# Weight slot storage in SBUF and the save and reload of the split mixer weights through DRAM

A Trainium2 kernel in raw Bass, reviewed for correctness before it was run.

## The reference

~~~python
import math
import jax, jax.numpy as jnp
from jax import lax
import numpy as np
D_MODEL = 1024
BATCH = 1
SEQ = 2048
DEPTH = 1
CHUNK = 64
PLE_DIM = 256
CONV_DIM = 512
CONV_WIDTH = 31
N_HEADS = 8
N_KV_HEADS = 2
HEAD_DIM = 64
ATTN_DIM = N_HEADS * HEAD_DIM
KV_DIM = N_KV_HEADS * HEAD_DIM
GROUP = N_HEADS // N_KV_HEADS
WINDOW = 128
WINDOW_CHUNKS = WINDOW // CHUNK
ROPE_THETA = 10000.0
D_FF = 2816
FFN_CONV_WIDTH = 3
N_BRANCHES = 2
EPS = 1e-6
IN_DIM = 2 * CONV_DIM + ATTN_DIM + 2 * KV_DIM + N_BRANCHES * D_MODEL
kernel_name = "hybrid_conformer_swa_sink_gated_block"
def rms_norm(x, g):
    xf = x.astype(jnp.float32)
    y = xf * lax.rsqrt(jnp.mean(xf * xf, axis=-1, keepdims=True) + EPS)
    return (y * g.astype(jnp.float32)).astype(x.dtype)
def layer_norm(x, g, b):
    xf = x.astype(jnp.float32)
    mu = jnp.mean(xf, axis=-1, keepdims=True)
    var = jnp.mean(jnp.square(xf - mu), axis=-1, keepdims=True)
    y = (xf - mu) * lax.rsqrt(var + EPS)
    return (y * g.astype(jnp.float32) + b.astype(jnp.float32)).astype(x.dtype)
def causal_depthwise_conv(x, w, b):
    K, C = w.shape
    y = lax.conv_general_dilated(
        x, w[:, None, :].astype(x.dtype), window_strides=(1,), padding=[(K - 1, 0)],
        dimension_numbers=('NWC', 'WIO', 'NWC'), feature_group_count=C)
    return y + b.astype(x.dtype)
def apply_rope(t, positions):
    half = HEAD_DIM // 2
    inv_freq = ROPE_THETA ** (-jnp.arange(half, dtype=jnp.float32) / half)
    ang = positions.astype(jnp.float32)[..., None] * inv_freq
    cos = jnp.cos(ang)[:, :, None, :]
    sin = jnp.sin(ang)[:, :, None, :]
    tf = t.astype(jnp.float32)
    t1, t2 = tf[..., :half], tf[..., half:]
    return jnp.concatenate([t1 * cos - t2 * sin, t2 * cos + t1 * sin], axis=-1).astype(t.dtype)
def sliding_window_sink_attention(q, k, v, sinks):
    B, S = q.shape[0], q.shape[1]
    nc = S // CHUNK
    qc = q.reshape(B, nc, CHUNK, N_KV_HEADS, GROUP, HEAD_DIM)
    kc = k.reshape(B, nc, CHUNK, N_KV_HEADS, HEAD_DIM)
    vc = v.reshape(B, nc, CHUNK, N_KV_HEADS, HEAD_DIM)
    def band(t):
        pad = jnp.zeros_like(t[:, :WINDOW_CHUNKS - 1])
        tp = jnp.concatenate([pad, t], axis=1)
        return jnp.concatenate([tp[:, j:j + nc] for j in range(WINDOW_CHUNKS)], axis=2)
    kb, vb = band(kc), band(vc)
    scale = HEAD_DIM ** -0.5
    scores = jnp.einsum('bnqhgd,bnkhd->bnhgqk', qc, kb,
                        preferred_element_type=jnp.float32) * scale
    key_chunk = (jnp.arange(nc)[:, None] - (WINDOW_CHUNKS - 1)
                 + jnp.arange(WINDOW)[None, :] // CHUNK)
    valid = (key_chunk >= 0)[None, :, None, None, None, :]
    scores = jnp.where(valid, scores, -jnp.inf)
    sink = sinks.astype(jnp.float32).reshape(1, 1, N_KV_HEADS, GROUP, 1, 1)
    m = jnp.maximum(jnp.max(scores, axis=-1, keepdims=True), sink)
    pr = jnp.exp(scores - m)
    denom = jnp.sum(pr, axis=-1, keepdims=True) + jnp.exp(sink - m)
    pr = (pr / denom).astype(v.dtype)
    out = jnp.einsum('bnhgqk,bnkhd->bnqhgd', pr, vb)
    return out.reshape(B, S, ATTN_DIM)
def _normal(k, shape, scale):
    return jax.random.normal(k, shape, jnp.float32) * scale
def setup_inputs(seed: int = 0) -> dict:
    key = jax.random.key(seed)
    ks = jax.random.split(key, 24)
    L, D = DEPTH, D_MODEL
    gain = lambda k, n: 1.0 + _normal(k, (L, n), 0.05)
    return {
        "x": _normal(ks[0], (BATCH, SEQ, D), 1.0),
        "p": _normal(ks[1], (DEPTH, BATCH, SEQ, PLE_DIM), 1.0),
        "positions": (jnp.arange(SEQ, dtype=jnp.int32)[None, :]
                      + jax.random.randint(ks[2], (BATCH, 1), 0, 1024, dtype=jnp.int32)),
        "g_pre_mix": gain(ks[3], D),
        "w_in": _normal(ks[4], (L, D, IN_DIM), D ** -0.5),
        "conv_dw_w": _normal(ks[5], (L, CONV_WIDTH, CONV_DIM), CONV_WIDTH ** -0.5),
        "conv_dw_b": _normal(ks[6], (L, CONV_DIM), 0.02),
        "conv_ln_g": gain(ks[7], CONV_DIM),
        "conv_ln_b": _normal(ks[8], (L, CONV_DIM), 0.02),
        "w_conv_out": _normal(ks[9], (L, CONV_DIM, D), CONV_DIM ** -0.5),
        "attn_sinks": _normal(ks[10], (L, N_HEADS), 1.0),
        "w_attn_out": _normal(ks[11], (L, ATTN_DIM, D), ATTN_DIM ** -0.5),
        "w_out": _normal(ks[12], (L, D, D), D ** -0.5),
        "g_post_mix": gain(ks[13], D),
        "g_pre_ffn": gain(ks[14], D),
        "w_up": _normal(ks[15], (L, D, 2 * D_FF), D ** -0.5),
        "ffn_dw_w": _normal(ks[16], (L, FFN_CONV_WIDTH, D_FF), FFN_CONV_WIDTH ** -0.5),
        "ffn_dw_b": _normal(ks[17], (L, D_FF), 0.02),
        "w_down": _normal(ks[18], (L, D_FF, D), D_FF ** -0.5),
        "g_post_ffn": gain(ks[19], D),
        "w_ple": _normal(ks[20], (L, PLE_DIM, D), PLE_DIM ** -0.5),
        "w_ple_gate": _normal(ks[21], (L, D, D), D ** -0.5),
    }
def reference(x, p, positions, g_pre_mix, w_in, conv_dw_w, conv_dw_b, conv_ln_g, conv_ln_b,
              w_conv_out, attn_sinks, w_attn_out, w_out, g_post_mix, g_pre_ffn, w_up,
              ffn_dw_w, ffn_dw_b, w_down, g_post_ffn, w_ple, w_ple_gate):
    B, S, D = x.shape
    h = x
    split_at = [2 * CONV_DIM, 2 * CONV_DIM + ATTN_DIM, 2 * CONV_DIM + ATTN_DIM + KV_DIM,
                2 * CONV_DIM + ATTN_DIM + 2 * KV_DIM]
    for i in range(DEPTH):
        u = rms_norm(h, g_pre_mix[i])
        z = u @ w_in[i]
        z_glu, q, k, v, z_gate = jnp.split(z, split_at, axis=-1)
        a, b = jnp.split(z_glu, 2, axis=-1)
        c = a * jax.nn.sigmoid(b)
        c = causal_depthwise_conv(c, conv_dw_w[i], conv_dw_b[i])
        c = jax.nn.silu(layer_norm(c, conv_ln_g[i], conv_ln_b[i]))
        y_conv = c @ w_conv_out[i]
        q = apply_rope(q.reshape(B, S, N_HEADS, HEAD_DIM), positions)
        k = apply_rope(k.reshape(B, S, N_KV_HEADS, HEAD_DIM), positions)
        v = v.reshape(B, S, N_KV_HEADS, HEAD_DIM)
        y_attn = sliding_window_sink_attention(q, k, v, attn_sinks[i]) @ w_attn_out[i]
        gates = jax.nn.sigmoid(z_gate).reshape(B, S, N_BRANCHES, D)
        y = gates[:, :, 0, :] * y_conv + gates[:, :, 1, :] * y_attn
        h = h + rms_norm(y @ w_out[i], g_post_mix[i])
        u = rms_norm(h, g_pre_ffn[i])
        gate, val = jnp.split(u @ w_up[i], 2, axis=-1)
        gate = causal_depthwise_conv(gate, ffn_dw_w[i], ffn_dw_b[i])
        f = (jax.nn.gelu(gate, approximate=True) * val) @ w_down[i]
        h = h + rms_norm(f, g_post_ffn[i])
        h = h + (p[i] @ w_ple[i]) * jax.nn.sigmoid(h @ w_ple_gate[i])
    return h
_drawn_inputs = setup_inputs
def setup_inputs(seed=0):
    import zlib
    import numpy as np
    out = dict(_drawn_inputs(seed))
    spreads = {}
    factors = {'conv_ln_b': 3.695, 'attn_sinks': 8.0, 'ffn_dw_b': 5.066}
    for name, (base, spread) in spreads.items():
        noise = np.random.default_rng([zlib.crc32(name.encode()), seed]).standard_normal(out[name].shape)
        drawn = base * np.exp(spread * noise) if base else spread * noise
        out[name] = __import__('jax').numpy.asarray(drawn.astype(out[name].dtype))
    for name, factor in factors.items():
        out[name] = (out[name] * factor).astype(out[name].dtype)
    return out
~~~

## The kernel before

This version passed the check below.

Parts that the change does not touch are left out, as marked.

~~~python
from contextlib import ExitStack
import numpy as np
import concourse.bass as bass
from concourse import mybir
F32 = mybir.dt.float32
F32R = mybir.dt.float32r
I32 = mybir.dt.int32
ALU = mybir.AluOpType
ACT = mybir.ActivationFunctionType
AX = mybir.AxisListType
ds = bass.ds
P = 128
D = 1024
SEQ = 2048
T = 512
CHUNKS = SEQ // T
TT = T // P
KD_ = D // P
CONV = 512
NC = CONV // P
TAPS = 31
HALO = TAPS - 1
HEADS = 8
HD = 64
PAIRS = HEADS // 2
CH = 64
SUB = T // CH
FF = 2816
NF = FF // P
FB = (0, 4, 10, 16, NF)
GROUPS = len(FB) - 1
PLE = 256
NP = PLE // P
EPS = 1e-6
SCALE = HD ** -0.5
SLOTS = 3
H4 = KD_ // 2
PRODUCTS = 7
B_GLU = 0
B_QKV = B_GLU + 2 * NC
B_GA = B_QKV + PAIRS + 2
B_MRG = B_GA + KD_
B_WO = B_MRG + 2 * KD_
B_WP = B_WO + KD_
B_PG = B_WP + NP * KD_ // 8
B_DN = B_PG + KD_
NB = B_DN + GROUPS * KD_
B_UP = NB
UPS = NF * PRODUCTS // 2
GB_BLOCK = [B_MRG + i for i in (0, 1, 3, 5, 8, 9, 12, 13)]
AT_BLOCK = [B_MRG + i for i in (2, 6, 10, 14)]
CV_BLOCK = [B_MRG + i for i in (4, 7, 11, 15)]
MERGE_ORDER = [b for i in range(4) for b in (GB_BLOCK[2 * i], GB_BLOCK[2 * i + 1], AT_BLOCK[i])] + CV_BLOCK
EARLY = 1
EARLY_TILES = 4
def ple_first_tile(c):
    return EARLY_TILES if c == EARLY else 0
def projected(a):
    return [(c, j) for c in (a, a + 1) for j in range(ple_first_tile(c), KD_)]
def block_order():
    order = [(EARLY, B_WP)]
    for c in range(CHUNKS):
        order += [(c, b) for b in range(B_GLU, B_MRG)]
        order += [(c, b) for b in MERGE_ORDER]
        order += [(c, b) for b in range(B_WO, B_WP)]
    for a in range(0, CHUNKS, 2):
        order += [(a, B_UP + i) for i in range(UPS)]
        order += [(c, B_WP + j // 4) for c, j in projected(a) if j % 4 == 0]
        order += [(a, B_DN + i) for i in range((GROUPS - 1) * KD_)]
        order += [(c, B_DN + (GROUPS - 1) * KD_ + j) for c in (a, a + 1) for j in range(KD_)]
        order += [(c, B_PG + j) for c in (a, a + 1) for j in range(KD_)]
    return order
ORDER = block_order()
PLACE = {cb: n for n, cb in enumerate(ORDER)}
assert len(PLACE) == len(ORDER)
SPLIT = []
KEPT = []
LOADED = []
STORED = []
_loads, _stores = [0] * SLOTS, [0] * SLOTS
_count = 0
for _n, (_c, _b) in enumerate(ORDER):
    _split = _b >= B_WP or _c == 0
    _kept = _b < B_WP and _c == 0
    _count += _split
    SPLIT.append(_count if _split else 0)
    KEPT.append(_kept)
    _loads[_n % SLOTS] += 16 if _split and _b < B_UP else 32
    _stores[_n % SLOTS] += 32 if _kept else 0
    LOADED.append(_loads[_n % SLOTS])
    STORED.append(_stores[_n % SLOTS])
def block_tiles(b):
    if B_DN <= b < B_UP:
        q = (b - B_DN) // KD_
        return FB[q + 1] - FB[q]
    return 8
SUM_PLACE = {1: 3, 2: 0, 4: 2, 5: 1}
RAW_PLACE = {0: 0, 3: 1, 6: 3}
SUM_STEPS = NF * H4
SUM_AT_BLOCK = [n for n, (c, b) in enumerate(ORDER) if 1 <= c and B_GLU + 4 <= b < B_WO]
assert len(SUM_AT_BLOCK) > SUM_STEPS
def comb_order(a):
    return (3, 2, 0, 1, 6, 4, 5) if a else (0, 3, 1, 2, 6, 4, 5)
COLS = {}
def _col(name, n):
    COLS[name] = sum(w for _, w in COLS.values()), n
for _name, _n in (("g_pre_mix", KD_), ("conv_w", NC * TAPS), ("conv_b", NC), ("ln_g", NC), ("ln_b", NC),
                  ("g_post_mix", KD_), ("g_pre_ffn", KD_), ("ffn_w", NF * 3), ("ffn_b", NF), ("g_post_ffn", KD_),
                  ("sinks", 2 * PAIRS), ("inv_freq", 1), ("sin_sign", 1), ("half_pi", 1), ("eps", 1)):
    _col(_name, _n)
NCOL = sum(w for _, w in COLS.values())
X, LN, POST, PRE, PF = range(5)
def norm_order():
    order = [(X, 0), (LN, 0)]
    for c in range(CHUNKS):
        if c + 1 < CHUNKS:
            order.append((X, c + 1))
        order += [(POST, c), (PRE, c)]
        if c + 1 < CHUNKS:
            order.append((LN, c + 1))
    return order + [(PF, c) for c in range(CHUNKS)]
SUM_AT = {key: n for n, key in enumerate(norm_order())}
def summed_in_parts(key):
    return key != (X, 0)
def rounded_with_root(key):
    return summed_in_parts(key) and key[0] != LN and key != (X, 1)
PART_AT = {key: n for n, key in enumerate(key for key in norm_order() if summed_in_parts(key))}
SQ_AT = {}
_count = 0
for _key in SUM_AT:
    SQ_AT[_key] = _count
    if _key != (X, 0):
        _count += NC if _key[0] == LN else KD_
TWO_PI = 2 * np.pi
C1 = 6.28125
C2 = float(np.floor((TWO_PI - C1) * 2 ** 20) / 2 ** 20)
C3 = float(np.float32(TWO_PI - C1 - C2))
MAGIC = 1.5 * 2 ** 23
PI_IN = 3.1415925
def build_kernel(nc, x, p, positions, weights, up_raw, up_quads, columns, identity, split_weights, up_sums, ple_kept, h_kept,
                 u2_kept, diff_kept, f_kept, out):
    with ExitStack() as ctx:
        top = [(nc.sbuf_base + 63) // 64 * 64]
        def region(nbytes):
            at = top[0]
            top[0] += (nbytes + 63) // 64 * 64
            assert top[0] <= nc.sbuf_usable_end, top[0]
            return at
        def sb(name, shape, dt, at=None):
            n = 4 * int(np.prod(shape[1:]))
            return nc.alloc_sbuf_tensor_at(name, shape, dt, offset=region(n) if at is None else at)
        K = 1024
        w_hi = sb("w_hi", [P, SLOTS, 8, P], F32R)
        at = region(SLOTS * 4 * K)
        w_lo = sb("w_lo", [P, SLOTS, 8, P], F32R, at)
        w_stage = sb("w_stage", [P, SLOTS, 8, P], F32, at)
        big = region(112 * K)
        u_hi = sb("u_hi", [P, KD_, T], F32R, big)
        u_lo = sb("u_lo", [P, KD_, T], F32R, big + 16 * K)
        y_hi = sb("y_hi", [P, KD_, T], F32R, big + 32 * K)
        y_lo = sb("y_lo", [P, KD_, T], F32R, big + 48 * K)
        y_part = sb("y_part", [P, KD_, T], F32, big + 48 * K)
        ca_hi = sb("ca_hi", [P, KD_, T], F32R, big + 64 * K)
        ca_lo = sb("ca_lo", [P, KD_, T], F32R, big + 80 * K)
        early_p_hi = sb("early_p_hi", [P, NP, T], F32R, big + 64 * K)
        early_p_lo = sb("early_p_lo", [P, NP, T], F32R, big + 68 * K)
        gate_a = sb("gate_a", [P, KD_, T], F32, big + 96 * K)
        acc = sb("acc", [P, KD_, T], F32, big + 96 * K)
        comb_hi, comb_lo, comb_raw = [], [], []
        for i, k in enumerate((0, 16, 64, 80, 32, 48, 96)):
            comb_hi.append(sb(f"comb_hi_{i}", [P, H4, T], F32R, big + k * K))
            comb_lo.append(sb(f"comb_lo_{i}", [P, H4, T], F32R, big + (k + 8) * K))
            comb_raw.append(sb(f"comb_raw_{i}", [P, H4, T], F32, big + (k + 8) * K))
        ring_hi = [sb(f"ring_hi_{i}", [P, 2, T], F32R, big + 8 * i * K) for i in range(12)]
        ring_lo = [sb(f"ring_lo_{i}", [P, 2, T], F32R, big + (8 * i + 4) * K) for i in range(12)]
        at = region(16 * K)
        h = sb("h", [P, KD_, T], F32, at)
        second_acc = sb("second_acc", [P, KD_, T], F32, at)
        at = region(4 * (NC * (HALO + T) + NC * T))
        conv_in = sb("conv_in", [P, NC, HALO + T], F32, at)
        conv_acc = sb("conv_acc", [P, NC, T], F32, at + 4 * NC * (HALO + T))
        x_in = sb("x_in", [P, KD_, T], F32, at)
        last_acc = sb("last_acc", [P, KD_, T], F32, at)
        p_hi_t = sb("p_hi_t", [P, 2, NP, T], F32R, at)
        p_lo_t = sb("p_lo_t", [P, 2, NP, T], F32R, at + 8 * K)
        h_mix = sb("h_mix", [P, KD_, T], F32, at)
        ple_b = sb("ple_b", [P, KD_, T], F32, at)
        conv_halo = sb("conv_halo", [P, NC, HALO], F32)
        ffn_halo = sb("ffn_halo", [P, NF, 2], F32)
        at = region(4 * (CH + T + (TT + TT + 1) * P + T))
        kT = sb("kT", [P, CH + T], F32, at)
        v_odd = sb("v_odd", [P, TT, P], F32, at + 4 * (CH + T))
        v_even = sb("v_even", [P, TT + 1, P], F32, at + 4 * (CH + T + TT * P))
        v_feat = sb("v_feat", [P, T], F32, at + 4 * (CH + T + (TT + TT + 1) * P))
        first_a = sb("first_a", [P, T], F32, at)
        first_b = sb("first_b", [P, T], F32, at + 2 * K)
        crossing = sb("crossing", [P, T], F32, at + 4 * K)
        val_b = sb("val_b", [P, T], F32, at + 6 * K)
        ple_a = sb("ple_a", [P, 4, T], F32, at)
        at = region(16 * K)
        q_block = sb("q_block", [P, SUB, PAIRS, CH], F32, at)
        rope_b = sb("rope_b", [P, 2, T], F32, at + 8 * K)
        probT = sb("probT", [P, 2, PAIRS, P], F32, at + 8 * K)
        angle = sb("angle", [P, T], F32, at + 12 * K)
        pos_i = sb("pos_i", [P, T], I32, at + 12 * K)
        turns = sb("turns", [P, T], F32, at + 14 * K)
        low_b = sb("low_b", [P, H4, T], F32, at)
        high_b = sb("high_b", [P, H4, T], F32, at + 8 * K)
        f_hi = sb("f_hi", [P, 2, T], F32R, at)
        f_lo = sb("f_lo", [P, 2, T], F32R, at + 4 * K)
        g_conv = sb("g_conv", [P, 2 * T], F32, at + 8 * K)
        at = region(8 * K)
        sin_t = sb("sin_t", [P, T], F32, at)
        cos_t = sb("cos_t", [P, T], F32, at + 2 * K)
# ... lines 215 to 219 left out
        ple_a2 = sb("ple_a2", [P, 2, T], F32, at)
        at = region(4 * K)
        h_tmp = sb("h_tmp", [P, 2, T], F32, at)
        silu_c = sb("silu_c", [P, 2, T], F32, at)
        p_feat = sb("p_feat", [P, NP, T], F32, at)
        u_tmp = sb("u_tmp", [P, 2, T], F32, at)
        at = region(2 * K)
        ssum = sb("ssum", [P, T], F32, at)
        s_lo = sb("s_lo", [P, T], F32R, at)
        s_hi = sb("s_hi", [P, T], F32R)
        sq = sb("sq", [P, 2, T], F32)
        r_row = sb("r_row", [P, T], F32)
        at = region(4 * K)
        up_quad = sb("up_quad", [P, 2, 4, P], F32, at)
        prev_bias = sb("prev_bias", [P, CH], F32, at)
# ... lines 235 to 238 left out
        warmed = sb("warmed", [P, 1], F32)
        at = region(32 * 7)
        s_max = sb("s_max", [P, 2 * PAIRS], F32, at)
        s_m = sb("s_m", [P, 2 * PAIRS], F32, at + 32 * 1)
# ... lines 243 to 247 left out
        ps = ctx.enter_context(nc.psum_tensor("ps", [P, 8, T], F32))
        BC = 7
        GLU_BANK = (1, 3), (0, 2), (1, 3), (4, 5)
        XS = 5
        EARLY_BANK = 1, 0, 2, XS
        FIRST_ROOT = 4
        FIRST_U = 6, 7
        FIRST_RUN = ((TAPS - 1, 6),), ((TAPS - 1, 7),), ((23, 4), (TAPS - 1, 1)), ((23, 5), (TAPS - 1, 3))
        LATER_RUN = ((10, 6), (TAPS - 1, 4)), ((10, 7), (TAPS - 1, 5)), ((9, 4), (TAPS - 1, 1)), ((9, 5), (TAPS - 1, 3))
        QK_BANK = 0, 2, 1, 3, 4
        V_BANK = 5
        GA_BANK = 2
        SC = 0
        PV = 6
        GB_BANK, CV_BANK, AT_BANK = (0, 2), (1, 3), (4, 5)
        WO_BANK = 0, 2, 6, 7, 1, 3, 4, 5
        UP_BANK = (0, 1, 2), (3, 4, 5)
        WP_BANK = 6, 7, 0, 1
        DN_BANK = 2, 3, 4, 5
        PG_BANK = 0, 1, 2, 6, 3, 4, 5
# ... lines 268 to 270 left out
        def column_range(name):
            first, n = COLS[name]
            return col[:, first:first + n]
        def four(ap):
            return ap.rearrange("p (t n) -> p t n", t=TT)
        def sum_bank(kind, c):
            return BC if kind != X else 6 if c == 1 else XS
        def scaled(c, f):
            return u_tmp[:, f % 2] if c else ps[:, FIRST_U[f % 2]]
        def sem(name):
            return ctx.enter_context(nc.semaphore(name))
# ... lines 282 to 295 left out
        DIFF_LOADS = 53, 59, 66, 73
        DIFF_UNITS = 15, 17, 19, 21
        DOWN = down_order()
        DOWN_AT = {qjs: m for m, qjs in enumerate(DOWN)}
        COPIED = 2 * KD_
        ADDED = len(DOWN) - COPIED
# ... lines 302 to 326 left out
        x_loaded = [sem(f"x_loaded_{t}") for t in range(TT)]
        w_loaded = [sem(f"w_loaded_{i}") for i in range(SLOTS)]
        w_stored = [sem(f"w_stored_{i}") for i in range(SLOTS)]
        setup = sem("setup")
        block_done = sem("block_done")
# ... lines 332 to 360 left out
        SETUPS = 7
        early_p, early_hi, early_lo, early_done, early_out, early_stored = map(
            sem, ("early_p", "early_hi", "early_lo", "early_done", "early_out", "early_stored"))
        x_even, x_odd, x_pair = map(sem, ("x_even", "x_odd", "x_pair"))
        quad_loaded = [sem(f"quad_loaded_{i}") for i in range(2)]
        quad_stored = [sem(f"quad_stored_{i}") for i in range(2)]
        quad_step, quad_summed = map(sem, ("quad_step", "quad_summed"))
        ones_rounded, mean_hi, mean_lo = map(sem, ("ones_rounded", "mean_hi", "mean_lo"))
        block = ctx.enter_context(nc.Block())
        def wait_product(engine, a, t, i):
            at = PRODUCTS * t + i
            if at % 2:
                engine.wait_ge(block_done, PLACE[a, B_UP + at // 2] + 1)
            else:
                engine.wait_ge(half_done, a // 2 * UPS + at // 2 + 1)
        def product_copied(unit, i):
            return 3 * unit + i + 1
        def gate_added(unit, i):
            return 3 * unit + (0, 2)[i] + 1
        def value_crossed(unit):
            return 3 * unit + 2
        def wait_before(engine, a):
            engine.wait_ge(block_done, PLACE[a, B_UP])
        @block.sync
        def _(sp):
            def load_x(c, k):
                sp.dma_start(x_in[:, 2 * k:2 * k + 2], x[c, :, 2 * k:2 * k + 2]).then_inc(x_loaded[k], 16)
            def load_h(c, k):
                sp.dma_start(h[:, 2 * k:2 * k + 2], x[c, :, 2 * k:2 * k + 2]).then_inc(xh_loaded, 16)
            def load_positions(c):
                sp.dma_start(pos_i[:, :], positions[0:1, ds(c * T, T)].broadcast_to([P, T])).then_inc(pos_loaded, 16)
            def load_quad(at, slot, half):
                t, i = divmod(at, PRODUCTS)
                into = w_stage[:, slot, 4 * half:4 * half + 4]
                if i in RAW_PLACE:
                    sp.dma_start(into.rearrange("p k n -> p (k n)"), up_raw[t, RAW_PLACE[i]]).then_inc(w_loaded[slot], 16)
                else:
                    sp.dma_start(into, up_sums[t, :, :, ds(SUM_PLACE[i] * P, P)].rearrange("k p n -> p k n")).then_inc(
                        w_loaded[slot], 16)
            def load_block(n):
                b = ORDER[n][1]
                slot = n % SLOTS
                if n >= SLOTS:
                    sp.wait_ge(block_done, n - SLOTS + 1)
                    if KEPT[n - SLOTS]:
                        sp.wait_ge(w_stored[slot], STORED[n - SLOTS])
                if b >= B_UP:
                    load_quad(2 * (b - B_UP), slot, 0)
                    load_quad(2 * (b - B_UP) + 1, slot, 1)
                elif SPLIT[n]:
                    many = block_tiles(b)
                    sp.dma_start(w_stage[:, slot, 0:many].rearrange("p k n -> p (k n)"),
                                 weights[b, :, 0:many * P]).then_inc(w_loaded[slot], 16)
                else:
                    sp.dma_start(w_hi[:, slot].bitcast(F32).rearrange("p k n -> p (k n)"),
                                 split_weights[b, 0]).then_inc(w_loaded[slot], 16)
                    sp.dma_start(w_lo[:, slot].bitcast(F32).rearrange("p k n -> p (k n)"),
                                 split_weights[b, 1]).then_inc(w_loaded[slot], 16)
            def store_block(n):
                b = ORDER[n][1]
                slot = n % SLOTS
                sp.wait_ge(w_lo_ready, SPLIT[n])
                sp.dma_start(split_weights[b, 0],
                             w_hi[:, slot].bitcast(F32).rearrange("p k n -> p (k n)")).then_inc(w_stored[slot], 16)
                sp.dma_start(split_weights[b, 1],
                             w_lo[:, slot].bitcast(F32).rearrange("p k n -> p (k n)")).then_inc(w_stored[slot], 16)
            def load_quads(step):
                t, k = step // H4, step % H4
                if step >= 2:
                    sp.wait_ge(quad_stored[step % 2], 16 * (step // 2))
                sp.dma_start(up_quad[:, step % 2].rearrange("p q n -> p (q n)"), up_quads[t, k]).then_inc(
                    quad_loaded[step % 2], 16)
            def store_sums(step):
                t, k = step // H4, step % H4
                sp.wait_ge(quad_summed, step + 1)
                sp.dma_start(up_sums[t, k], up_quad[:, step % 2].rearrange("p q n -> p (q n)")).then_inc(
                    quad_stored[step % 2], 16)
            def load_raw(tiles, c, first, k, there):
                sp.wait_ge(u2_stored, (c + 1) * 16 * KD_)
                sp.dma_start(tiles[:, 2 * k:2 * k + 2], u2_kept[c, :, ds(first + 2 * k, 2)]).then_inc(there, 16)
            def load_diff(tiles, i, k, there):
                sp.wait_ge(diff_stored, 16 * H4)
                sp.dma_start(tiles[:, 2 * k:2 * k + 2],
                             diff_kept[ds(2 * k, 2), :, ds(i * T, T)].rearrange("k p t -> p k t")).then_inc(there, 16)
            def load_f(a, q, k):
                t = FB[q] + k
                slot = ring_slot(q, k)
                sp.wait_ge(f_stored, (a // 2 * NF + t + 1) * 32)
                sp.dma_start(ring_hi[slot][:, :, :].bitcast(F32).rearrange("p s t -> p (s t)"), f_kept[t, 0]).then_inc(
                    ring_loaded[slot], 16)
                sp.dma_start(ring_lo[slot][:, :, :].bitcast(F32).rearrange("p s t -> p (s t)"), f_kept[t, 1]).then_inc(
                    ring_loaded[slot], 16)
            def load_h_mix(c, k):
                sp.wait_ge(h_stored, (c + 1) * 16 * KD_)
                sp.dma_start(h_mix[:, 2 * k:2 * k + 2], h_kept[c, :, 2 * k:2 * k + 2]).then_inc(h_loaded[k], 16)
            def ple_there(c):
                sp.wait_ge(ple_stored, 16 * sum(len(projected(i)) for i in range(0, c + 1, 2)))
                if c == EARLY:
                    sp.wait_ge(early_stored, 16)
            def mixer_loads(n, c, b):
                rows = (GB_BLOCK[7], AT_BLOCK[3], CV_BLOCK[0], CV_BLOCK[1]) if c == 0 else (
                    CV_BLOCK[2], CV_BLOCK[3], B_WO, B_WO + 1)
                if c + 1 < CHUNKS and b in rows:
                    sp.wait_ge(silu_ready, (c + 1) * NC)
                    load_x(c + 1, rows.index(b))
                if c + 1 < CHUNKS and b == B_WO + 2:
                    sp.wait_ge(trig_ready, 2 * (c + 1))
                    load_positions(c + 1)
                if B_GA < b <= B_GA + TT:
                    if c == 0:
                        sp.wait_ge(early_stored, 16)
                    else:
                        sp.wait_ge(h_stored, c * 16 * KD_)
                        sp.wait_ge(u2_ready, c * KD_)
                    load_h(c, b - B_GA - 1)
                if c + 1 == CHUNKS:
                    at = n - PLACE[c, MERGE_ORDER[0]]
                    if 3 <= at < 5:
                        load_raw(low_b, 1, 0, at - 3, low_b_loaded)
# ... lines 480 to 485 left out
            def up_loads(n, c, b):
                if c == 0 and b - B_UP in DIFF_LOADS:
                    k = DIFF_LOADS.index(b - B_UP)
                    sp.wait_ge(u2_stored, CHUNKS * 16 * KD_)
                    if k == 0:
# ... lines 491 to 493 left out
                    for i in range(4):
                        sp.dma_start(h[:, i], u2_kept[2 + i // 2, :, H4 * (i % 2) + k]).then_inc(tiles_loaded, 16)
                if b == B_UP + 35:
                    if c == 0:
                        sp.wait_ge(h_mid, CHUNKS * KD_)
                    else:
                        sp.wait_ge(h3_mid, c * KD_)
                    sp.dma_start(p_feat[:, :, :], p[c]).then_inc(p_loaded, 16)
                if b == B_UP + 61:
                    sp.wait_ge(p_lo, (c + 1) * NP)
                    sp.dma_start(p_feat[:, :, :], p[c + 1]).then_inc(p_loaded, 16)
            def down_loads(n, c, b):
                a = c - c % 2
                at = n - PLACE[a, B_WP]
                for k in ((0, 1), (2,), (3,))[at] if 0 <= at < 3 else ():
                    load_f(a, 0, k)
# ... lines 510 to 557 left out
            for n in range(len(ORDER)):
                c, b = ORDER[n]
                if n >= SLOTS and KEPT[n - (SLOTS - 1)]:
                    store_block(n - (SLOTS - 1))
                if b == B_UP and c == 0:
                    for i in range(2):
                        sp.wait_ge(quad_stored[i], 16 * SUM_STEPS // 2)
                load_block(n)
                if n and b < B_WP:
                    mixer_loads(n, c, b)
                elif b >= B_UP:
                    up_loads(n, c, b)
                elif n and (b >= B_DN or b < B_PG):
# ... lines 571 to 573 left out
                if n in SUM_AT_BLOCK:
# ... lines 575 to 577 left out
                    if step < SUM_STEPS:
                        load_quads(step)
                if n == SLOTS - 1:
                    load_positions(0)
                    sp.dma_start(ident[:, :], identity).then_inc(ident_loaded, 16)
        @block.gpsimd
        def _(pool):
            def split(n):
                slot = n % SLOTS
                many = block_tiles(ORDER[n][1])
                pool.wait_ge(w_loaded[slot], LOADED[n])
                nc.gpsimd.tensor_copy(w_hi[:, slot, 0:many], w_stage[:, slot, 0:many]).then_inc(w_hi_ready, 1)
                pool.wait_ge(w_hi_ready, SPLIT[n])
                for k in range(0, many, 2):
                    end = min(k + 2, many)
                    last = nc.gpsimd.tensor_tensor(w_lo[:, slot, k:end], w_stage[:, slot, k:end],
                                                   w_hi[:, slot, k:end].bitcast(F32), ALU.subtract)
                last.then_inc(w_lo_ready, 1)
            for n in range(SUM_AT_BLOCK[0]):
# ... lines 597 to 612 left out
        def _(act):
# ... lines 614 to 747 left out
            def early_evict(j):
                if j + 1 < EARLY_TILES:
                    act.wait_ge(early_done, j + 1)
                else:
                    done(EARLY, B_WP)
                copy(h[:, KD_ - EARLY_TILES + j], ps[:, EARLY_BANK[j]], ACT.Copy).then_inc(early_out, 1)
            def comb_round(a, i):
# ... lines 755 to 860 left out
            def ple_evict(a, m):
# ... lines 862 to 867 left out
                if j % 4 == 3:
                    done(c, B_WP + j // 4)
                else:
                    act.wait_ge(ple_done, (before + m) // 4 * 3 + (before + m) % 4 + 1)
# ... lines 872 to 1048 left out
        def _(pe):
            pe.wait_ge(setup, SETUPS)
            def ready(c, b):
# ... lines 1052 to 1054 left out
                else:
                    pe.wait_ge(w_loaded[n % SLOTS], LOADED[n])
            def product(bank, c, b, kk, hi, lo, start, stop):
                slot = PLACE[c, b] % SLOTS
                nc.tensor.matmul(bank, w_hi[:, slot, kk], hi, start=start, stop=False)
                nc.tensor.matmul(bank, w_hi[:, slot, kk], lo, start=False, stop=False)
                return nc.tensor.matmul(bank, w_lo[:, slot, kk], hi, start=False, stop=stop)
            def rounded_there(c, b):
                pe.wait_ge(w_hi_ready, SPLIT[PLACE[c, b]])
            def by_rounded(bank, c, b, kk, hi, lo, start):
                slot = PLACE[c, b] % SLOTS
                nc.tensor.matmul(bank, w_hi[:, slot, kk], hi, start=start, stop=False)
                nc.tensor.matmul(bank, w_hi[:, slot, kk], lo, start=False, stop=False)
            def by_remainder(bank, c, b, kk, hi, stop):
                return nc.tensor.matmul(bank, w_lo[:, PLACE[c, b] % SLOTS, kk], hi, start=False, stop=stop)
            def full_block(c, b, bank, hi, lo, between=None, at=4):
                if SPLIT[PLACE[c, b]]:
# ... lines 1072 to 1087 left out
            def by_tile(c, b, banks, hi, lo, hi_there, lo_there, count, between=None):
                n = len(banks)
                if SPLIT[PLACE[c, b]]:
                    for i in range(n):
# ... lines 1092 to 1095 left out
                        for k in ks:
                            first = k * n % 8
                            slot = PLACE[c, b + i] % SLOTS
                            pe.wait_ge(hi_there, count + k + 1)
                            for o in range(n):
                                nc.tensor.matmul(ps[:, banks[o]], w_hi[:, slot, first + o], hi[:, k], start=(k == 0), stop=False)
                            pe.wait_ge(lo_there, count + k + 1)
                            for o in range(n):
                                nc.tensor.matmul(ps[:, banks[o]], w_hi[:, slot, first + o], lo[:, k], start=False, stop=False)
                        ready(c, b + i)
                        for k in ks:
# ... lines 1107 to 1110 left out
                for k in range(8):
                    if k == 4 and between is not None:
                        between()
                    if k % (8 // n) == 0:
                        ready(c, b + k * n // 8)
                    slot, first = PLACE[c, b + k * n // 8] % SLOTS, k * n % 8
                    pe.wait_ge(hi_there, count + k + 1)
                    for o in range(n):
                        nc.tensor.matmul(ps[:, banks[o]], w_hi[:, slot, first + o], hi[:, k], start=(k == 0), stop=False)
                        nc.tensor.matmul(ps[:, banks[o]], w_lo[:, slot, first + o], hi[:, k], start=False, stop=False)
                    pe.wait_ge(lo_there, count + k + 1)
                    for o in range(n):
                        last = nc.tensor.matmul(ps[:, banks[o]], w_hi[:, slot, first + o], lo[:, k], start=False,
                                                stop=(k == 7))
                    if (k + 1) * n % 8 == 0:
# ... lines 1126 to 1260 left out
            def up_product(a, t, i, bank, start, stop):
                at = PRODUCTS * t + i
                b = B_UP + at // 2
                slot, first = PLACE[a, b] % SLOTS, H4 * (at % 2)
                rounded_there(a, b)
                for k in range(H4):
                    nc.tensor.matmul(ps[:, bank], w_hi[:, slot, first + k], comb_hi[i][:, k], start=start and k == 0,
                                     stop=False, skip_group_check=True)
                    nc.tensor.matmul(ps[:, bank], w_hi[:, slot, first + k], comb_lo[i][:, k], start=False, stop=False,
                                     skip_group_check=True)
                ready(a, b)
                for k in range(H4):
                    last = nc.tensor.matmul(ps[:, bank], w_lo[:, slot, first + k], comb_hi[i][:, k], start=False,
                                            stop=stop and k == H4 - 1, skip_group_check=True)
                last.then_inc(block_done if at % 2 else half_done, 1)
# ... lines 1276 to 1309 left out
            def early_tiles():
                slot = PLACE[EARLY, B_WP] % SLOTS
                tiles = [(j, k, ps[:, EARLY_BANK[j]]) for j in range(EARLY_TILES) for k in range(NP)]
                rounded_there(EARLY, B_WP)
                pe.wait_ge(early_hi, NP)
                for j, k, bank in tiles:
                    if EARLY_BANK[j] == XS:
                        pe.wait_ge(row_step, 2 * SUM_AT[X, 0] + 1)
                    nc.tensor.matmul(bank, w_hi[:, slot, NP * j + k], early_p_hi[:, k], start=k == 0, stop=False)
                pe.wait_ge(early_lo, NP)
                for j, k, bank in tiles:
                    nc.tensor.matmul(bank, w_hi[:, slot, NP * j + k], early_p_lo[:, k], start=False, stop=False)
                ready(EARLY, B_WP)
                for j, k, bank in tiles:
                    last = by_remainder(bank, EARLY, B_WP, NP * j + k, early_p_hi[:, k], k == NP - 1)
                    if k == NP - 1:
                        last.then_inc(early_done if j + 1 < EARLY_TILES else block_done, 1)
            def projection(a):
# ... lines 1328 to 1330 left out
                for m in range(0, len(projected(a)), 4):
                    c, first = projected(a)[m]
                    b = B_WP + first // 4
                    rounded_there(c, b)
                    for j in range(4):
# ... lines 1336 to 1448 left out
        def _(dve):
            V = nc.vector
# ... lines 1451 to 2101 left out
            tiles.extend([np.zeros((P, P), np.float32)] * (8 - FB[q + 1] + FB[q]))
    stream = np.stack(tiles).reshape(NB, 8, P, P)
    return np.ascontiguousarray(stream.transpose(0, 2, 1, 3)).reshape(NB, P, 8 * P)
def up_blocks(w_up):
    return np.ascontiguousarray(np.stack([[np.concatenate(
        [w_up[(half + k) * P:(half + k + 1) * P, n * P:(n + 1) * P] for k in range(H4)], axis=1)
        for n in (t, NF + t) for half in (0, H4)] for t in range(NF)]))
def up_quads(w_up):
    return np.ascontiguousarray(np.stack([[np.concatenate(
        [w_up[(half + k) * P:(half + k + 1) * P, n * P:(n + 1) * P] for n in (t, NF + t) for half in (0, H4)], axis=1)
        for k in range(H4)] for t in range(NF)]))
def column_array(g_pre_mix, conv_dw_w, conv_dw_b, conv_ln_g, conv_ln_b, g_post_mix, g_pre_ffn, ffn_dw_w, ffn_dw_b,
                 g_post_ffn, attn_sinks):
    def cols(v):
        return v.reshape(-1, P).T
    def taps(w):
        return w.T.reshape(-1, P, w.shape[0]).transpose(1, 0, 2).reshape(P, -1)
    half = HD // 2
    inv_freq = (10000.0 ** (-np.arange(half) / half)).astype(np.float32)
    sign = np.where(np.arange(P) % HD < half, -1.0, 1.0).astype(np.float32)
    parts = {
        "g_pre_mix": cols(g_pre_mix), "conv_w": taps(conv_dw_w), "conv_b": cols(conv_dw_b), "ln_g": cols(conv_ln_g),
        "ln_b": cols(conv_ln_b), "g_post_mix": cols(g_post_mix), "g_pre_ffn": cols(g_pre_ffn), "ffn_w": taps(ffn_dw_w),
        "ffn_b": cols(ffn_dw_b), "g_post_ffn": cols(g_post_ffn),
        "sinks": np.repeat(np.repeat(attn_sinks.reshape(2, 1, 2, 2), 2, axis=1).reshape(8, 2).T, CH, axis=0),
        "inv_freq": np.tile(inv_freq, P // half)[:, None], "sin_sign": sign[:, None],
        "half_pi": np.full((P, 1), np.pi / 2, np.float32),
        "eps": np.full((P, 1), EPS, np.float32),
    }
    return np.ascontiguousarray(np.concatenate([parts[n] for n in COLS], axis=1))
def by_chunk(rows):
    return np.ascontiguousarray(rows.reshape(CHUNKS, T, -1, P).transpose(0, 3, 2, 1))
def kernel(x, p, positions, g_pre_mix, w_in, conv_dw_w, conv_dw_b, conv_ln_g, conv_ln_b, w_conv_out, attn_sinks,
           w_attn_out, w_out, g_post_mix, g_pre_ffn, w_up, ffn_dw_w, ffn_dw_b, w_down, g_post_ffn, w_ple, w_ple_gate):
    import concourse.bacc as bacc
    from concourse.bass_utils import run_bass_kernel_spmd
    n = {k: np.asarray(v) for k, v in locals().items() if k not in ("bacc", "run_bass_kernel_spmd")}
    arrays = {
        "x": by_chunk(n["x"][0]),
        "p": by_chunk(n["p"][0, 0]),
        "positions": np.ascontiguousarray(n["positions"]),
        "weights": weight_stream(*(n[k][0] for k in ("w_in", "w_conv_out", "w_attn_out", "w_out", "w_down", "w_ple",
                                                     "w_ple_gate"))),
        "up_raw": up_blocks(n["w_up"][0]),
        "up_quads": up_quads(n["w_up"][0]),
        "columns": column_array(*(n[k][0] for k in ("g_pre_mix", "conv_dw_w", "conv_dw_b", "conv_ln_g", "conv_ln_b",
                                                    "g_post_mix", "g_pre_ffn", "ffn_dw_w", "ffn_dw_b", "g_post_ffn",
                                                    "attn_sinks"))),
        "identity": np.eye(P, dtype=np.float32),
    }
    nc = bacc.Bacc("TRN2", target_bir_lowering=False, num_devices=1, dynamic_dma_scratch_size=1024)
    args = {k: nc.dram_tensor(f"in_{k}", a.shape, mybir.dt.from_np(a.dtype), kind="ExternalInput").ap()
            for k, a in arrays.items()}
    split_weights = nc.dram_tensor("split_weights", (B_WP, 2, P, 8 * P), F32, kind="Internal").ap()
    up_sums = nc.dram_tensor("up_sums", (NF, 4, P, H4 * P), F32, kind="Internal").ap()
    ple_kept = nc.dram_tensor("ple_kept", (CHUNKS, P, KD_, T), F32, kind="Internal").ap()
    h_kept = nc.dram_tensor("h_kept", (CHUNKS, P, KD_, T), F32, kind="Internal").ap()
    u2_kept = nc.dram_tensor("u2_kept", (CHUNKS, P, KD_, T), F32, kind="Internal").ap()
    diff_kept = nc.dram_tensor("diff_kept", (H4, P, 4 * T), F32, kind="Internal").ap()
    f_kept = nc.dram_tensor("f_kept", (NF, 2, P, 2 * T), F32, kind="Internal").ap()
    out = nc.dram_tensor("out_h", (CHUNKS, P, KD_, T), F32, kind="ExternalOutput").ap()
    build_kernel(nc, split_weights=split_weights, up_sums=up_sums, ple_kept=ple_kept, h_kept=h_kept, u2_kept=u2_kept,
                 diff_kept=diff_kept, f_kept=f_kept, out=out, **args)
    got = run_bass_kernel_spmd(nc, [{f"in_{k}": a for k, a in arrays.items()}], core_ids=[0])
    return got.results[0]["out_h"].reshape(CHUNKS, P, KD_, T).transpose(0, 3, 2, 1).reshape(1, SEQ, D)
~~~

## The change

Each weight slot now holds its rounded half and its remainder side by side in one SBUF tensor, with a float32 view at the same address for the DMAs. A split mixer block is therefore saved to DRAM with one 1 MiB transfer in chunk 0, and loaded with one transfer in the later chunks, where each used to take two of 512 KiB. The DRAM scratch `split_weights` becomes partition-major so that each partition's two halves are contiguous. The load and store semaphore tables are recounted to match.

~~~diff
--- before.py
+++ after.py
@@ -84,10 +84,10 @@
     _kept = _b < B_WP and _c == 0
     _count += _split
     SPLIT.append(_count if _split else 0)
     KEPT.append(_kept)
-    _loads[_n % SLOTS] += 16 if _split and _b < B_UP else 32
-    _stores[_n % SLOTS] += 32 if _kept else 0
+    _loads[_n % SLOTS] += 32 if _b >= B_UP else 16
+    _stores[_n % SLOTS] += 16 if _kept else 0
     LOADED.append(_loads[_n % SLOTS])
     STORED.append(_stores[_n % SLOTS])
 def block_tiles(b):
     if B_DN <= b < B_UP:
@@ -149,12 +149,12 @@
         def sb(name, shape, dt, at=None):
             n = 4 * int(np.prod(shape[1:]))
             return nc.alloc_sbuf_tensor_at(name, shape, dt, offset=region(n) if at is None else at)
         K = 1024
-        w_hi = sb("w_hi", [P, SLOTS, 8, P], F32R)
-        at = region(SLOTS * 4 * K)
-        w_lo = sb("w_lo", [P, SLOTS, 8, P], F32R, at)
-        w_stage = sb("w_stage", [P, SLOTS, 8, P], F32, at)
+        at = region(SLOTS * 8 * K)
+        w_parts = sb("w_parts", [P, SLOTS, 2, 8, P], F32R, at)
+        w_given = sb("w_given", [P, SLOTS, 2, 8, P], F32, at)
+        w_hi, w_lo, w_stage = w_parts[:, :, 0], w_parts[:, :, 1], w_given[:, :, 1]
         big = region(112 * K)
         u_hi = sb("u_hi", [P, KD_, T], F32R, big)
         u_lo = sb("u_lo", [P, KD_, T], F32R, big + 16 * K)
         y_hi = sb("y_hi", [P, KD_, T], F32R, big + 32 * K)
@@ -411,20 +411,16 @@
                     many = block_tiles(b)
                     sp.dma_start(w_stage[:, slot, 0:many].rearrange("p k n -> p (k n)"),
                                  weights[b, :, 0:many * P]).then_inc(w_loaded[slot], 16)
                 else:
-                    sp.dma_start(w_hi[:, slot].bitcast(F32).rearrange("p k n -> p (k n)"),
-                                 split_weights[b, 0]).then_inc(w_loaded[slot], 16)
-                    sp.dma_start(w_lo[:, slot].bitcast(F32).rearrange("p k n -> p (k n)"),
-                                 split_weights[b, 1]).then_inc(w_loaded[slot], 16)
+                    sp.dma_start(w_given[:, slot].rearrange("p s k n -> p (s k n)"),
+                                 split_weights[b]).then_inc(w_loaded[slot], 16)
             def store_block(n):
                 b = ORDER[n][1]
                 slot = n % SLOTS
                 sp.wait_ge(w_lo_ready, SPLIT[n])
-                sp.dma_start(split_weights[b, 0],
-                             w_hi[:, slot].bitcast(F32).rearrange("p k n -> p (k n)")).then_inc(w_stored[slot], 16)
-                sp.dma_start(split_weights[b, 1],
-                             w_lo[:, slot].bitcast(F32).rearrange("p k n -> p (k n)")).then_inc(w_stored[slot], 16)
+                sp.dma_start(split_weights[b],
+                             w_given[:, slot].rearrange("p s k n -> p (s k n)")).then_inc(w_stored[slot], 16)
             def load_quads(step):
                 t, k = step // H4, step % H4
                 if step >= 2:
                     sp.wait_ge(quad_stored[step % 2], 16 * (step // 2))
@@ -2151,9 +2147,9 @@
     }
     nc = bacc.Bacc("TRN2", target_bir_lowering=False, num_devices=1, dynamic_dma_scratch_size=1024)
     args = {k: nc.dram_tensor(f"in_{k}", a.shape, mybir.dt.from_np(a.dtype), kind="ExternalInput").ap()
             for k, a in arrays.items()}
-    split_weights = nc.dram_tensor("split_weights", (B_WP, 2, P, 8 * P), F32, kind="Internal").ap()
+    split_weights = nc.dram_tensor("split_weights", (B_WP, P, 2 * 8 * P), F32, kind="Internal").ap()
     up_sums = nc.dram_tensor("up_sums", (NF, 4, P, H4 * P), F32, kind="Internal").ap()
     ple_kept = nc.dram_tensor("ple_kept", (CHUNKS, P, KD_, T), F32, kind="Internal").ap()
     h_kept = nc.dram_tensor("h_kept", (CHUNKS, P, KD_, T), F32, kind="Internal").ap()
     u2_kept = nc.dram_tensor("u2_kept", (CHUNKS, P, KD_, T), F32, kind="Internal").ap()
~~~

## The check

The check is the build for the chip, then a run in the instruction-level simulator with its race detector on. The run must end, and the outputs must be finite and agree with the reference within bounds. The ways it can end:

A. it passes
B. a data race: two accesses to the same memory (SBUF, PSUM or DRAM) that nothing orders, a PSUM bank conflict among them
C. a semaphore race: a wait that different increments can meet, or an increment or clear that is not ordered with a wait and can change what the wait sees
D. deadlock or hang: instructions wait on each other for ever, whether the build finds the cycle, the simulator stops, or the run times out
E. NaN or inf turns up in an output or on the way
F. wrong values: finite, but they differ from the reference by more than the check allows
G. a read of memory that was never written or still holds another tile's data, or an access out of bounds
H. the build refuses the kernel: no space, an operand or instruction that the hardware rules do not allow, or a check of the builder such as low-precision accumulation
I. the chip stops the program with an error

## The review, before the run

**Layout.** `w_parts` and `w_given` have the same shape `[P, SLOTS, 2, 8, P]` and the same offset `at`. `w_lo` is part 1 of the first and `w_stage` is part 1 of the second, so the in-place subtraction in `split` still reads and writes identical bytes. `w_hi` is part 0, which no staging load touches. Per partition, slot s holds hi at 8s KiB and lo at 8s+4 KiB. The region is 24 KiB, equal to the two former 12 KiB regions, so `sbuf_usable_end` is no tighter. The next line, `big = region(112 * K)`, does not use `at`.

**Views.** `w_hi`, `w_lo` and `w_stage` are now access patterns instead of tensors. Each use shown indexes them as `[:, slot, kk]` or `[:, slot, 0:many]`, then possibly `bitcast` or `rearrange`. Access patterns are indexed this way elsewhere, for example `up_raw[t, RAW_PLACE[i]]`. The merge `"p s k n -> p (s k n)"` has steps 1024, 128, 1, so it collapses to 2048 contiguous floats. `split_weights[b]` is `[P, 2048]`, and both transfers use the same order.

**Dtype.** The DMAs go float32 to float32 through `w_given`, so SP issues no cast. The Trainium skill's DMA page allows casts only from GpSimd. Matmuls still read F32R views. The reloaded bytes are values that the pool had already rounded.

**Load counts.** A block with `_b >= B_UP` issues two `load_quad` transfers, 32. Every other block, split or reloaded, issues one, 16. This matches `_loads += 32 if _b >= B_UP else 16`. With B_WP = 46, chunk 0 is n = 1..46, chunk 1 starts at 47 and the up blocks start at 185. Slot 0 receives n = 0 and then 3, 6, ..., 45, so `LOADED[45]` = 256. The reload at n = 48 brings it to 272, the value that `ready` waits for. No wait is for part of a reload.

**Store counts.** One DMA adds 16 and the table adds 16 per kept block. `STORED[44]` = 240 in slot 2, `STORED[45]` = 240 in slot 0 and `STORED[46]` = 256 in slot 1. These are waited for at n = 47, 48 and 49. The store of block m is issued at the start of iteration m+2, and its wait comes at m+3, so SP never waits for a store it has yet to issue. n = 2 skips the store branch because n < SLOTS, and block 0 is not kept.

**Store against producers.** The combined store reads both halves after `sp.wait_ge(w_lo_ready, SPLIT[n])`. The pool starts the subtraction only after `w_hi_ready`, so that wait covers both halves. Kept blocks are below B_WP and have eight tiles, so no unwritten byte is stored.

**Slot reuse.** A reload overwrites both halves. It comes after `block_done >= n - SLOTS + 1` and, for a kept predecessor, after `w_stored`. For a split load, the pool's later write of `w_hi` follows `w_loaded`. That load was issued after the same two waits, so neither the previous matmuls nor the previous store can still be reading.

**DRAM.** `split_weights[b]` is written about iteration n+2 of chunk 0, awaited at n+3 and read first 46 iterations after n. Chunks 2 and 3 only read it.

**Hang.** The DMA order on SP and all waits keep their places; only the values shrink. Each partition's row is 8 KiB, so descriptor counts stay small.

**Numerics.** The matmul operands and their order are unchanged.

**Least trust.** The least certain point is that tensors became nested access patterns, with uses in code not shown (part of `full_block`, part of `by_tile`). A literal 32 for stores or reloads there would be stale. The visible waits all go through `LOADED` and `STORED`, and the former two transfers on one semaphore left no sound partial wait to depend on.

Chances: A 93%, B 1.5%, C 0.5%, D 1%, E 0.5%, F 1%, G 0.5%, H 1.5%, I 0.5%.

Forecast: A

## The result

The version read memory that it had not written, or went out of bounds.

~~~text
RuntimeError: Attempt to read data for sbuf tensor w_given_50 (id: 7) accessed memory that's potentially conflicting with
  - w_parts_49 (line 151, 
~~~

## The repair

A later version passed the same check. Against the failing version:

~~~diff
--- before.py
+++ after.py
@@ -406,26 +406,26 @@
                         sp.wait_ge(w_stored[slot], STORED[n - SLOTS])
                 if b >= B_UP:
                     load_quad(2 * (b - B_UP), slot, 0)
                     load_quad(2 * (b - B_UP) + 1, slot, 1)
                 elif SPLIT[n]:
                     many = block_tiles(b)
                     sp.dma_start(w_stage[:, slot, 0:many].rearrange("p k n -> p (k n)"),
                                  weights[b, :, 0:many * P]).then_inc(w_loaded[slot], 16)
                 else:
-                    sp.dma_start(w_given[:, slot].rearrange("p s k n -> p (s k n)"),
+                    sp.dma_start(w_parts[:, slot].bitcast(F32).rearrange("p s k n -> p (s k n)"),
                                  split_weights[b]).then_inc(w_loaded[slot], 16)
             def store_block(n):
                 b = ORDER[n][1]
                 slot = n % SLOTS
                 sp.wait_ge(w_lo_ready, SPLIT[n])
                 sp.dma_start(split_weights[b],
-                             w_given[:, slot].rearrange("p s k n -> p (s k n)")).then_inc(w_stored[slot], 16)
+                             w_parts[:, slot].bitcast(F32).rearrange("p s k n -> p (s k n)")).then_inc(w_stored[slot], 16)
             def load_quads(step):
                 t, k = step // H4, step % H4
                 if step >= 2:
                     sp.wait_ge(quad_stored[step % 2], 16 * (step // 2))
                 sp.dma_start(up_quad[:, step % 2].rearrange("p q n -> p (q n)"), up_quads[t, k]).then_inc(
                     quad_loaded[step % 2], 16)
             def store_sums(step):
                 t, k = step // H4, step % H4
                 sp.wait_ge(quad_summed, step + 1)
~~~

## Which parts matter

Each of these was run through the same check:

- only the part of the repair at lines 415 to 415 (from `sp.dma_start(w_given[:, slot].rearrange("p s k n -> p (s k n)"),`) of the failing version: read memory that it had not written, or went out of bounds, as before
- only the part of the repair at lines 422 to 422 (from `w_given[:, slot].rearrange("p s k n -> p (s k n)")).then_inc(w_stored[`) of the failing version: read memory that it had not written, or went out of bounds ("RuntimeError: Attempt to read data for sbuf tensor w_parts_49 (id: 6) accessed memory that's potentially conflicting with /   - w_given_50 (line 151, ")

## Why

**The fault.** The change allocates two tensors over the same bytes. `w_parts` (F32R) and `w_given` (F32) have the same shape and the same offset `at`. The engines write a finished split block through the first: `w_hi` and `w_lo` are `w_parts[:, :, 0]` and `w_parts[:, :, 1]`. The save to DRAM reads the second:

`w_given[:, slot].rearrange("p s k n -> p (s k n)")`

As the messages and the runs of parts indicate, the simulator tracks which tensor last wrote a stretch of memory. Here it refused a read through another tensor at the same address.

**Order of events.** In chunk 0 every block is split.

- The block's DMA lands in `w_stage`, which is part 1 of `w_given`.
- The pool's `tensor_copy` writes `w_hi`, so part 0 of the slot belongs to `w_parts`.
- The `tensor_tensor` writes `w_lo`, so part 1 passes from `w_given` to `w_parts`.
- After `sp.wait_ge(w_lo_ready, SPLIT[n])`, SP reads both parts as `w_given`.

The first such store is of block 1, at n = 3 of SP's loop. The branch needs `n >= SLOTS`, and block 0 is not kept. Part 0 of that slot had never been written as `w_given`, and part 1 no longer counted as `w_given`. The message agrees with this: a read of `w_given_50` is reported as potentially conflicting with `w_parts_49`. Its line 151 is the allocation call inside `sb`, not the read.

**A second fault behind the first.** The reload writes `w_given[:, slot]`, and the PE then reads `w_hi` and `w_lo`, which are `w_parts`. It starts in chunk 1. One early block plus 46 blocks of chunk 0 come first, so the first reload is at n = 47, long after the first store.

**The repair.** Both DMAs now use `w_parts[:, slot].bitcast(F32)`. This keeps the single transfer and the float32 type, and it names the tensor that the engines write and read. The runs of parts show that both lines are needed:

- With only the load line repaired, the check fails as before, because the store still reads `w_given`.
- With only the store line repaired, the message turns round: a read of `w_parts_49` conflicts with `w_given_50`. Since the full repair passes, that read must be of a reloaded block.

The address, bytes, order and semaphores are the same before and after the repair. It changes the name under which the bytes are reached, so it satisfies the checker's bookkeeping and cures no wrong data in the shown code.

**What is not at fault.** The halved counts in `_loads` and `_stores`, the slot layout and the new shape of `split_weights` stay as the change made them, and the repaired version passes. Aliasing as such is also allowed. The old `w_lo` and `w_stage` shared bytes and passed. `w_stage` is still a view of `w_given` after the repair, and the pool reads it only after a DMA through that same tensor.

**Not settled.** The message is cut off, so the failing instruction is inferred from the code and the runs of parts. The exact granularity of the tracking is not shown either.

## On a chip

By the code shown, only the checker objects. Both tensors have the same shape, element size and offset, the DMAs are float32 to float32, and the same waits order them, so the bytes moved would be the same. This rests on the code; no chip run is shown.

## The review in hindsight

The step that fell short, though what it says of the bytes holds, is under "Store against producers": "that wait covers both halves. Kept blocks are below B_WP and have eight tiles, so no unwritten byte is stored." It checked that the bytes at the address were written, and took for granted that the tensor name did not matter. "Layout" says "identical bytes" of the pool's subtraction, and there it is enough, because `w_stage` is read under the name its DMA wrote.

Asking of each read which tensor last wrote the bytes would have shown the mismatch. The pool writes `w_hi` and `w_lo`, both views of `w_parts`; the store reads `w_given`. The removed lines pointed the same way: they stored and reloaded through `w_hi[:, slot].bitcast(F32)` and `w_lo[:, slot].bitcast(F32)`, the names the engines use. `load_f` does the same with `ring_hi` and `ring_lo`.

The least trust went to nested access patterns in code not shown, while the two new DMA operands were in plain view. The counts, waits and layout were worked out correctly, as the repaired version's pass bears out.

## What to carry to other kernels

When two tensors are laid over the same bytes, list for every read the tensor through which those bytes were last written; in this simulator an ordered read at the right address was still refused under the other name. If a read only needs another dtype, take a `bitcast` of the tensor that was last written instead of allocating a second one over it. Check both directions, the save and the reload, since the first refusal hides the next.
